# A change to a kernel

A Trainium2 kernel in raw Bass. Each change is traced through the code before it is run; then its result is given, and at the end why.

## The inputs

From the reference program:

~~~python
D_MODEL = 1024
BATCH = 1
SEQ = 256
DEPTH = 2
N_MIXERS = 2
N_RET = (DEPTH + 1) // 2
N_LRU = DEPTH // 2
RET_HEADS = D_MODEL // 256
RET_DK = 256
RET_DV = 2 * RET_DK
RET_QK_W = RET_HEADS * RET_DK
RET_V_W = RET_HEADS * RET_DV
RET_CHUNK = 128
ROPE_BASE = 10000.0
LRU_WIDTH = 1536
LRU_BLOCK = 256
LRU_BLOCKS = LRU_WIDTH // LRU_BLOCK
LRU_CONV = 4
LRU_C = 8.0
D_FF = ((8 * D_MODEL // 3 + 255) // 256) * 256
NORM_EPS = 1e-6
DEPTH_2 = 1
GRID_W = 64
CTX_LEN = 256
D_SSD = D_MODEL
SSD_HEADDIM = 64
SSD_HEADS = D_SSD // SSD_HEADDIM
SSD_GROUPS = 4
SSD_HEADS_PER_GROUP = SSD_HEADS // SSD_GROUPS
SSD_STATE = 128
CONV_W = 5
CHUNK = 128
CONV_DIM = D_SSD + 2 * SSD_GROUPS * SSD_STATE
D_FOURIER = D_MODEL // 2
FOURIER_GROUPS = 4
FOURIER_CH = D_FOURIER // FOURIER_GROUPS
D_MIX = D_SSD + D_FOURIER
D_PROJ = D_SSD + CONV_DIM + 2 * SSD_HEADS + D_FOURIER
N_EXPERT_GROUPS = 4
EXPERTS_PER_GROUP = 8
N_EXPERTS = N_EXPERT_GROUPS * EXPERTS_PER_GROUP
TOP_K_INNER = 2
def setup_inputs(seed=0):
    out = dict(first_inputs(seed))
    for name, value in second_inputs(seed + 1).items():
        if name != "x":
            out[name + "_2"] = value
    return out
def setup_inputs(seed=0):
    import zlib
    import numpy as np
    out = dict(_drawn_inputs(seed))
    spreads = {}
    factors = {'lru_gate_b': 14.461,
     'ctx_2': 4.232,
     'norm1_2': 2.885,
     'conv_b_2': 8.0,
     'd_skip_2': 200.0,
     'ssd_norm_2': 3.546,
     'b_rg_2': 21.957,
     'b_re_2': 18.345,
     'norm2_2': 3.251}
    for name, (base, spread) in spreads.items():
        noise = np.random.default_rng([zlib.crc32(name.encode()), seed]).standard_normal(out[name].shape)
        drawn = base * np.exp(spread * noise) if base else spread * noise
        out[name] = jnp.asarray(drawn.astype(out[name].dtype))
    for name, factor in factors.items():
        out[name] = (out[name] * factor).astype(out[name].dtype)
    return out
~~~

## The kernel

This version passes the check below. Parts that the changes do not touch are left out, as marked.

~~~python
from contextlib import ExitStack
import numpy as np
import concourse.bass as bass
from concourse import mybir
F32 = mybir.dt.float32
F32R = mybir.dt.float32r
I32 = mybir.dt.int32
ALU = mybir.AluOpType
ACT = mybir.ActivationFunctionType
AX_X = mybir.AxisListType.X
P = 128
T = 256
D = 1024
KD = D // P
EPS = 1e-6
HEADS, DK, DV = 4, 256, 512
# ... lines 17 to 23 left out
SH, SP_, SG_, SN = 16, 64, 4, 128
KX, KB = D // P, SG_ * SN // P
# ... lines 26 to 29 left out
NG, NJ, FE = 4, 8, 512
NE = NG * NJ
KE = FE // P
CAP = 64
# ... lines 34 to 36 left out
CHUNK = BPC * P
SPLIT = 3
RING = 6
ROT = 6
# ... lines 41 to 46 stand in the diff
        ("eps", 1), ("desc", NJ), ("forward", 1), ("backward", 1), ("fold", 2)]
VOFF, _n = {}, 0
for _name, _w in _VEC:
    VOFF[_name] = (_n, _w)
    _n += _w
NVEC = _n
# ... lines 53 to 80 left out
CHUNK_UNIT = [(UNIT_AT["ssd_b" if _name == "ctx_b" else _name, _i * BPC // BPU + (_name == "lru_out")], _i * BPC % BPU * P) for _name, (_f, _c) in CHUNK_AT.items()
# ... lines 82 to 107 left out
for _i in range(KL):
    if _i == KL // 2:
        _mod(5)
    _seq.append(("lru_gate", _i))
# ... lines 112 to 120 left out
for _m in range(KX):
    _seq.append(("ssd_xs", _m))
    _seq.append(("turn_b", _m) if _m < TURN_LAG else ("turn", _m - TURN_LAG))
# ... lines 124 to 136 left out
    for pair in range(SH // 2):
# ... lines 138 to 156 left out
def two_blocks(nc, a, out):
    ctx = ExitStack()
    with ctx:
# ... lines 160 to 165 left out
        def sem(name):
            return ctx.enter_context(nc.semaphore(name))
        ps = ctx.enter_context(nc.psum_tensor("ps", [P, 8, 512], F32))
        base = {}
        ring = [sb(f"ring{s}", [P, UNIT]) for s in range(RING)]
        X = sb("X", [P, KD, T])
# ... lines 172 to 175 left out
        vec = sb("vec", [P, NVEC])
# ... lines 177 to 182 left out
        small = sb("small", [P, 640])
# ... lines 184 to 186 left out
        HM = sb("HM", [P, 2 * KD, T])
        SQ = sb("SQ", [P, KD, T])
        work = sb("work", [P, 13888])
        H, M = HM[:, 0:KD, :], HM[:, KD:2 * KD, :]
# ... lines 191 to 202 left out
        def col(name, i=0, n=1, rows=P):
            return vec[0:rows, VOFF[name][0] + i:VOFF[name][0] + i + n]
# ... lines 205 to 233 left out
        sp4, nsp4 = small[:, 96:96 + KL], small[:, 108:108 + KL]
        lsp = at(120, 3, KL, of=small)
        half_bias = small[:, 504:504 + 2 * KL]
# ... lines 237 to 244 left out
        def xs_both(m):
            lo, hi = m % 4 * T, 1536 + m * T
            return at(lo, 2, hi - lo)[:, :, 0:T]
        xs_tok, b_tok = at(5632, 4, D), at(9728, 2, KB * P)
# ... lines 249 to 254 left out
        elog, sneg, stot = small[0:ND, 161:162], small[0:ND, 160:161], small[0:ND, 162:163]
        tok6 = at(256, 6, ND, of=small)
        xw = cut(ring[SLOT[DENSE - 1]][:, :], 4, D)
# ... lines 258 to 269 left out
        rstd_tok, dev_tok = small[:, 452:454], small[:, 454:456]
        shift_bias = small[:, 456:456 + NG + NE]
# ... lines 272 to 274 left out
        t_hi, t_lo = over("HM", KD * T, "t_hi", 2, D), over("work", 11600, "t_lo", 2, D)
# ... lines 276 to 281 left out
        gs, hs, hT = at(4800, FE), at(5312, FE), at(6848, KE, P)
        yp_hi, yp_lo = over("work", 5824, "yp_hi", D), over("HM", 0, "yp_lo", D)
        gcol = at(448, 2, 1, of=small)
# ... lines 285 to 290 left out
        s = {n: sem(n) for n in (
            "ld_vec", "rtok_full", "rtok_ready", "g_ready", "gate_hi", "gate_lo",  "ld_glob", "ld_ret", "ld_ssd", "ld_ctx", "ld_wdt", "ld_wfour", "ld_route", "four_hi_ready", "y_hi_ready", "y_lo_ready", "dev_ready", "rtk_ready", "bias_ready",
            "ones_set", "csil_zero", "csil_ready", "w_hi_ready", "w_lo_ready", "chunk_used", "in_hi_ready", "in_lo_ready",
            "sq_ready", "osq_ready", "osum_ready", "sum_ready", "silu_ready", "hid_ready", "gy_ready", "pool_ready", "pool_step", "stats_full", "rstd_ready", "scaled_ready", "h_ready", "x_ready", "rope_done",
            "on_ready", "omv_ready", "osd_ready", "pads_zero", "uc_ready", "tap_ready", "lsp_dve", "lsp_act", "a_ready",
            "th_ready", "lsq_arg", "lsq_ready", "g_done", "go_hi_ready", "go_ready", "mod_full", "wt_ready", "ctx_sum", "ctx_full", "ctx_dev", "ctx_rstd", "ctx_v", "ctx_w", "ctx_hi_ready", "ctx_lo_ready", "coef_ready", "wdt_hi_ready", "wdt_lo_ready", "center_ready", "x_mod",
# ... lines 297 to 303 stand in the diff
            if t >= ROT:
                pe.wait_ge(bank_read[t % ROT], t // ROT)
        def await_full(eng, t):
            eng.wait_ge(bank_full[t % ROT], t // ROT + 1)
# ... lines 308 to 328 left out
        def await_norm(eng, n):
# ... lines 330 to 338 left out
            else:
                eng.wait_ge(s["h_ready"] if kind == "h" else s["x_ready"], KD * (i + 1))
        block = ctx.enter_context(nc.Block())
        @block.sync
        def _(sp):
            sp.dma_start(vec[:, :], a["vec"]).then_inc(s["ld_vec"], 16)
            for j, piece in enumerate(("x", "w", "x", "w", "x", "x", "w", "w")):
                if piece == "x":
                    n = (0, None, 1, None, 2, 3)[j]
                    sp.dma_start(X[:, 2 * n:2 * n + 2, :], a["x"][:, 2 * n:2 * n + 2, :]).then_inc(x_in[n], 16)
                else:
                    n = (None, 0, None, 1, None, None, 2, 3)[j]
                    part = slice(n * CHUNK, (n + 1) * CHUNK)
                    sp.dma_start(ring[0][:, part], a["dense"][0][:, part]).then_inc(first_in[n], 16)
            for u in range(1, DENSE):
                if TURN[u]:
                    sp.wait_ge(slot_used[SLOT[u]], TURN[u])
                if u == DENSE - 1:
                    await_full(sp, TILE["state", SG_ - 1])
                sp.dma_start(ring[SLOT[u]][:, :], a["dense"][u]).then_inc(slot_full[SLOT[u]], 16)
            def load_expert(n, unit):
                i = EXPERT_SLOT[n]
                sp.dma_start(ring[i][:, :], a["experts"][bass.ds(unit, 1)].rearrange("u p n -> (u p) n")).then_inc(
                    slot_full[i], 16)
            def slot_free(k, r, turn):
                back = r * (EXPERT_UNITS // RING - (k == RING - 1)) + turn
                sp.wait_ge(slot_used[EXPERT_SLOT[k]], back + (DENSE_USES[EXPERT_SLOT[k]] + (k == HELD_SHIFT)))
            def expert_rest(r):
                with sp.Fori(0, EXPERT_UNITS // RING - 2) as b:
# ... lines 368 to 373 left out
            for n in range(RING):
                if EXPERT_SLOT[n] == PART_SLOT:
                    sp.wait_ge(s["h_ready"], KD)
                    first = 0
                    for x in (flat_cst, act2[:, :, :].rearrange("p a b -> p (a b)"), lr2[:, :, :].rearrange("p a b -> p (a b)")):
                        part = a["experts"][RING][:, first:first + x.shape[1]]
                        sp.dma_start(x, part).then_inc(s["held_in"], 16)
                        first += x.shape[1]
                    sp.wait_ge(s["chunk_used"], CHUNKS)
                else:
                    if EXPERT_SLOT[n] == FOUR_SLOT:
                        sp.wait_ge(s["chunk_used"], MIX0 + FG)
                    sp.wait_ge(slot_used[EXPERT_SLOT[n]], DENSE_USES[EXPERT_SLOT[n]])
                load_expert(n, n)
            expert_rest(0)
            sp.wait_ge(s["route_ready"], 1)
            n_rounds = sp.value_load(rounds[0:1, 0:1], min_val=1, max_val=T // CAP)
            with sp.If(n_rounds > 1):
                with sp.Fori(1, n_rounds) as r:
                    for n in range(RING):
# ... lines 394 to 401 stand in the diff
        def _(pool):
            steps = [0]
            def settle(x):
                x.then_inc(s["pool_step"], 1)
# ... lines 406 to 414 left out
            rstd2 = rstd[:, :].unsqueeze(1).to_broadcast([P, 2, T])
# ... lines 416 to 418 left out
            pool.dma_start(iota[:, :], a["glob"][:, 0:CAP]).then_inc(s["ld_glob"], 16)
            pool.dma_start(ident[:, :], a["glob"][:, CAP:CAP + P]).then_inc(s["ld_glob"], 16)
            pool.dma_start(upper[:, :], a["glob"][:, CAP + P:CAP + 2 * P]).then_inc(s["ld_glob"], 16)
# ... lines 422 to 424 left out
            pool.wait_ge(s["rstd_ready"], 5)
            for j in range(KL):
                await_read(pool, TILE["lru_u", j] if j < KL // 2 else TILE["lru_y", j - KL // 2])
                v = upad[:, 2 * j:2 * j + 2, LPAD:] if j < KL // 2 else gy[:, 2 * j - KL:2 * j - KL + 2, :]
                pool.tensor_tensor(out=v, in0=v, in1=rstd2, op=ALU.mult).then_inc(s["pool_ready"], 1)
            pool.wait_ge(s["sum_ready"], 4)
            pool.wait_ge(s["ld_ctx"], 16)
            settle(pool.tensor_tensor(out=sqc, in0=cx, in1=cx, op=ALU.mult))
# ... lines 433 to 436 left out
            for j in range(4):
                c2 = cx[:, 2 * j:2 * j + 2, :]
                pool.tensor_tensor(out=c2, in0=c2, in1=lnb.unsqueeze(1).to_broadcast([P, 2, T]), op=ALU.mult).then_inc(s["ctx_v"], 1)
# ... lines 440 to 451 left out
            for h in range(SH):
# ... lines 453 to 455 left out
                cg = c_lat[:, h // 4:h // 4 + 1, :].to_broadcast([P, 2, T])
                pool.tensor_tensor(out=cut(ce_at[h % 4], 2, T), in0=cut(act2[:, h % 2, :], 2, T), in1=cg, op=ALU.mult).then_inc(
                    s["ce_ready"], 1)
            for j in (1, 2):
# ... lines 460 to 465 stand in the diff
            def weights(name, i):
                u = UNIT_AT[name, i]
                await_unit(pe, u)
                if u:
                    left.append(slot_used[SLOT[u - 1]])
                return ring[SLOT[u]]
            def mm(o, l, r, start, stop, inc=None):
                i = pe.matmul(o, l, r, start=start, stop=stop)
                if left:
                    assert inc is None
                    i.then_inc(left.pop(), 1)
                elif inc is not None:
                    i.then_inc(inc, 1)
                return i
# ... lines 480 to 500 left out
            def chunk_end():
                if behind[0]:
                    left.append(s["chunk_used"])
                behind[0] = False
            def split_gemm(name, mtiles, ktiles, hi, lo, ready=None, tile=None, first_m=0, unit=weights):
                for m in range(first_m, mtiles):
# ... lines 507 to 509 left out
                    for c in range(ktiles):
# ... lines 511 to 521 left out
                        mm(o, wh, lo[:, c, :], False, False)
# ... lines 523 to 595 left out
            pe.wait_ge(s["rstd_ready"], 1)
# ... lines 597 to 782 left out
            def dft_tokens(g):
# ... lines 784 to 786 left out
                for n, (tau, part, tab) in enumerate(((0, 0, clx), (1, 0, clx), (0, 1, slx), (1, 1, slx))):
                    lo = tau * 256 + part * P
# ... lines 789 to 850 left out
            for kind, i in head_order():
# ... lines 852 to 866 left out
                else:
# ... lines 868 to 875 left out
                    for part in range(6):
                        for h in (2 * i, 2 * i + 1):
                            rows, lo = slice(h % 2 * SP_, (h % 2 + 1) * SP_), h % 4 * SP_
# ... lines 879 to 956 left out
            def keep_busy(bk, n):
                for _ in range(2 * n):
                    pe.matmul(ps[:, bk, 0:P], ones[:, :], ones[:, :], start=True, stop=True)
            def scatter(use0, n0, par, end=False):
                for part in range(4):
                    if end and part % 2 == 0:
                        pe.wait_ge(s["ylo_ready"], n_rounds * NE + part // 2)
                        pe.wait_ge(s["yp_ready"], n_rounds * NE + part // 2)
                    if end and part > 1:
                        pe.wait_ge(s["x_ready"], KD * 4 + 2 * (part - 1))
                    else:
                        pe.wait_ge(s["sc_free"], use0 + (n0 + max(part, 1) + 1))
                    for m in range(2):
                        c = 2 * part + m
                        o = ps[:, 6 + (n0 + part) % 2, m * T:(m + 1) * T]
# ... lines 972 to 974 left out
            def gather(tp, half, first):
                for c in range(4 * half, 4 * half + 4):
                    o = ps[:, first + c % 4 // 2, c % 2 * T:(c % 2 + 1) * T]
# ... lines 978 to 984 left out
            for half in range(2):
                for tau in range(2):
                    await_read(pe, TILE["t_tok", 2 * half + tau])
                if half == 0:
                    pe.wait_ge(s["eq_ready"], 1)
                gather(0, half, GATHER0[half])
            pe.wait_ge(s["route_ready"], 1)
            pe.wait_ge(s["moe_init"], 1)
            n_rounds = pe.value_load(rounds[0:1, 0:1], min_val=1, max_val=T // CAP)
            with pe.Fori(0, n_rounds) as r:
                def four_pairs(b, begin):
                    turns = r * (EXPERT_UNITS // BODY) + b
                    for n in range(4):
                        pair, tp, par = turns * 4 + n, n // 2, n % 2
# ... lines 999 to 1001 left out
                        def await_half(j):
                            k = position(j)
                            i = EXPERT_SLOT[k]
                            of_round = EXPERT_UNITS // RING - (k == RING - 1)
                            pe.wait_ge(slot_full[i], r * (16 * of_round) + b * (16 * BODY // RING)
                                       + 16 * (DENSE_USES[i] - (i == 0) + n + (first or j > 0)))
                            return ring[i]
                        def release_half(j):
                            left.append(slot_used[EXPERT_SLOT[position(j)]])
                        left.append(slot_used[EXPERT_SLOT[RING - 1 if second else HELD_SHIFT]])
                        for up in range(2):
                            if up:
                                pe.wait_ge(s["yp_ready"], pair * 2 + 1)
                                pe.wait_ge(s["ylo_ready"], pair * 2 + 1)
                                scatter(turns * 20, 5 * n, 1 - par)
                            for c in range(KD):
                                held = second and not up and c < 4
                                if held and c == 0:
                                    pe.wait_ge(s["held_in"], 48)
                                elif c % 4 == 0:
                                    w = await_half(2 * up + c // 4)
                                    if c and not (second and not up):
                                        release_half(2 * up)
                                if par == 0 and up == 0:
                                    pe.wait_ge(s["xg_ready"], turns * 16 + (8 * tp + c + 1))
                                for e in range(2):
                                    lo = par * P + e * CAP
                                    mm(ps[e * CAP:(e + 1) * CAP, up, :], xg[:, tp, c, lo:lo + CAP],
# ... lines 1030 to 1032 left out
                            release_half(2 * up + 1)
                        pe.wait_ge(s["sc_free"], turns * 20 + (5 * n + 5))
                        for tau in range(2):
                            i = pe.transpose(ps[:, 6 + (5 * n + 4) % 2, tau * P:(tau + 1) * P],
                                             SGb[:, tp, tau, par * P:(par + 1) * P], ident[:, :])
                        i.then_inc(s["sc_full"], 1)
                        pe.wait_ge(s["sel_ready"], turns * 2 + (tp + 2))
                        gather(1 - tp, par, 2)
                        pe.wait_ge(s["hs_ready"], pair + 1)
                        for c in range(KE):
# ... lines 1043 to 1065 stand in the diff
            steps = [0]
            def fn(o, i, f, inc=None, **kw):
                x = act.activation(o, i, f, **kw)
                if inc is not None:
                    x.then_inc(inc, 1)
                return x
            def settle(x):
                x.then_inc(s["act_step"], 1)
                steps[0] += 1
                act.wait_ge(s["act_step"], steps[0])
            def read(t, o, f=ACT.Copy, cols=512, **kw):
                await_full(act, t)
                fn(o, bank(t)[:, 0:cols], f, bank_read[t % ROT], **kw)
            def pairs(v, j):
                return v[:, 2 * j:2 * j + 2, :].rearrange("p a b -> p (a b)")
            def squares(src, ready):
# ... lines 1082 to 1088 stand in the diff
                settle(fn(lnb[:, :], ps[:, bk, 0:T], ACT.Ln, scale=1.0 / D, bias=col("eps")))
                fn(rstd[:, :], lnb[:, :], ACT.Exp, s["rstd_ready"], scale=-0.5)
            def mixer_last(name):
                t = TILE[name, 3]
                fn(pairs(M, 3), bank(t), ACT.Copy, bank_read[t % ROT])
# ... lines 1094 to 1100 stand in the diff
                        if i:
                            act.wait_ge(s["x_ready"], KD * (i - 1) + c + 1)
                        else:
                            act.wait_ge(x_in[j], 16)
                        fn(in_hi[:, c, :], X[:, c, :], ACT.Identity, s["in_hi_ready"], scale=col("norm_g", 2 * i * KD + c))
                        if i == 0 and c == 2 * j and j < 3:
                            weights_hi(j + 1)
                    fn(pairs(sq2, j), pairs(X, j), ACT.Square, s["sq_ready"])
# ... lines 1109 to 1113 left out
                inv_rms(2 * i)
# ... lines 1115 to 1117 left out
                read(TILE["mod", i], act2[:, i % 2, :])
            def mixer_out(name, before=None):
                for j in range(4):
                    t = TILE[name, j]
# ... lines 1122 to 1128 stand in the diff
                        fn(pairs(M, j), bank(t), ACT.Copy, bank_read[t % ROT])
            def x_after(i):
                return lambda j: act.wait_ge(s["x_ready"], KD * i + 2 * j + 2)
            chunk = [0]
            def weights_hi(upto):
                for n in range(chunk[0], upto):
                    u, lo = CHUNK_UNIT[n]
# ... lines 1136 to 1145 left out
                    fn(part_hi(n)[:, :], ring[SLOT[u]][:, lo:lo + CHUNK], ACT.Copy, s["w_hi_ready"])
                chunk[0] = max(chunk[0], upto)
            def input_hi(i):
                for c in range(KD):
                    act.wait_ge(s["h_ready"], KD * i + c + 1)
                    fn(in_hi[:, c, :], H[:, c, :], ACT.Copy, s["in_hi_ready"])
                act.wait_ge(s["in_lo_ready"], KD * (i + 1))
            act.wait_ge(s["ones_set"], 1)
            fn(small[:, 501:502], ones[:, 0:1], ACT.Identity)
# ... lines 1155 to 1157 left out
            fn(csil[:, :, 0:2], cut(col("c", 0, 2 * KD), KD, 2), ACT.Silu, s["csil_ready"])
# ... lines 1159 to 1162 left out
            for j in range(8):
# ... lines 1164 to 1169 left out
                if j == 2:
                    act.wait_ge(s["lsp_dve"], 2)
                    fn(lsp[:, 2, :], lsp[:, 1, :], ACT.Ln, s["lsp_act"])
# ... lines 1173 to 1182 left out
            def deviation(h):
                for j in (2 * h, 2 * h + 1):
                    act.wait_ge(s["omv_ready"], j + 1)
                    fn(osd[:, j:j + 1], omv[:, j, 1:2], ACT.Sqrt, s["osd_ready"], bias=col("eps"))
# ... lines 1187 to 1199 left out
            def ffn(layer):
                for j in range(KF // 2):
                    weights_hi(chunks_by(f"ffn_in{layer}", 2 * j))
                    if layer and j == 4:
                        act.wait_ge(s["ctx_full"], 1)
                        fn(lnb, ps[:, STAT, T:2 * T], ACT.Sqrt, s["ctx_dev"], scale=1.0 / D, bias=col("eps"))
# ... lines 1206 to 1213 left out
            def first_tap(j):
                act.wait_ge(s["pool_ready"], j + 1)
                for i in (2 * j, 2 * j + 1):
                    fn(uc[:, i, :], upad[:, i, 0:T], ACT.Identity, s["tap_ready"], scale=col("lconv_w", i), bias=col("lconv_b", i))
# ... lines 1218 to 1255 left out
            def root(k):
                act.wait_ge(s["lsq_arg"], k + 1)
                u4 = uc[:, 4 * k:4 * k + 4, :].rearrange("p a b -> p (a b)")
                fn(u4, u4, ACT.Sqrt, s["lsq_ready"], scale=0.25)
# ... lines 1260 to 1279 left out
            root(2)
            third_hi(1)
            weights_hi(lo0 + 3)
            third_hi(2)
            weights_hi(lo0 + 6)
# ... lines 1285 to 1291 stand in the diff
            mod_read(10)
            mod_read(11)
            s0 = CHUNK_AT["ctx_b"][0]
            def square_of(j):
                act.wait_ge(s["x_ready"], KD * 3 + 2 * j + 2)
                fn(pairs(sq2, j), pairs(X, j), ACT.Square, s["sq_ready"])
            def center(t, dsts, kinds):
                await_full(act, t)
                for n, (o, m) in enumerate(zip(dsts, kinds)):
                    fn(o, bank(t)[:, n * T:(n + 1) * T], ACT.Identity, s["center_ready"], scale=col("conv_w", CPAD * 16 + m),
                       bias=col("conv_b", m))
            def center_both(m):
                t = TILE["ssd_xs", m]
                await_full(act, t)
                fn(xs_both(m), cut(bank(t), 2, T), ACT.Identity, s["center_ready"], scale=col("conv_w", CPAD * 16 + m),
                   bias=col("conv_b", m))
# ... lines 1308 to 1327 left out
            inv_rms(8)
# ... lines 1329 to 1341 left out
            for m in range(KX):
# ... lines 1343 to 1348 left out
                if m == 4:
                    act.wait_ge(s["dt_dve"], 1)
                    fn(dtb, dtb, ACT.Exp, s["dt_act"], scale=-1.0)
                    fn(elog, col("a_log", rows=ND), ACT.Exp, s["dt_act"])
                if m == 5:
                    act.wait_ge(s["dt_dve"], 2)
                    fn(dta, dtc, ACT.Ln, s["dt_act"])
# ... lines 1356 to 1422 left out
            for h in range(SH):
# ... lines 1424 to 1441 left out
                    act.wait_ge(s["ce_ready"], h - 1)
                fn(act2[:, h % 2, :], bank(t), ACT.Exp, bank_read[t % ROT])
                if h % 2 == 0:
                    act.wait_ge(s["rl_ready"], h // 2 + 1)
# ... lines 1446 to 1461 stand in the diff
                fn(pairs(SQ, j), pairs(X, j), ACT.Square, s["sq_ready"])
            act.wait_ge(s["rtok_full"], 2)
            fn(dev_tok, ps[:, STAT, T:T + 2], ACT.Sqrt, s["dev_ready"], scale=1.0 / D, bias=col("eps"))
            def token_rows(j):
# ... lines 1466 to 1469 left out
                half, tau = j // 2, j % 2
                fn(t_hi[:, tau, half * 512:(half + 1) * 512], bank(t), ACT.Copy, s["thi_ready"], scale=rstd_tok[:, tau:tau + 1])
# ... lines 1472 to 1479 left out
            def gathered(tp, half, first, count):
                for n in range(2):
                    act.wait_ge(s["gath_full"], count + (n + 1))
                    for m in range(2):
                        c = 4 * half + 2 * n + m
                        fn(xg[:, tp, c, :], ps[:, first + n, m * T:(m + 1) * T], ACT.Identity, s["xg_ready"],
# ... lines 1486 to 1489 left out
            n_rounds = act.value_load(rounds[0:1, 0:1], min_val=1, max_val=T // CAP)
            with act.Fori(0, n_rounds) as r:
                with act.Fori(0, EXPERT_UNITS // BODY) as b:
                    turns = r * (EXPERT_UNITS // BODY) + b
                    for n in range(4):
                        pair, tp, par = turns * 4 + n, n // 2, n % 2
                        act.wait_ge(s["gu_full"], pair * 2 + 1)
                        fn(gs, ps[:, 0, :], ACT.Silu, s["gs_ready"])
# ... lines 1498 to 1510 stand in the diff
            def settle(x):
                x.then_inc(s["dve_step"], 1)
                steps[0] += 1
                dve.wait_ge(s["dve_step"], steps[0])
            def tt(o, x, y, op, inc=None):
                i = dve.tensor_tensor(out=o, in0=x, in1=y, op=op)
                if inc is not None:
                    i.then_inc(inc, 1)
                return i
            def ts(o, x, s1, op0, s2=None, op1=None, inc=None):
                i = dve.tensor_scalar(o, x, s1, s2, op0, op1) if op1 is not None else dve.tensor_scalar(o, x, s1, None, op0)
                if inc is not None:
                    i.then_inc(inc, 1)
                return i
            def stt(o, x, sc, y, op0, op1, inc=None):
                i = dve.scalar_tensor_tensor(out=o, in0=x, scalar=sc, in1=y, op0=op0, op1=op1)
                if inc is not None:
                    i.then_inc(inc, 1)
                return i
            MUL, ADD, SUB, MAX, EQ = ALU.mult, ALU.add, ALU.subtract, ALU.max, ALU.is_equal
            def log1p_begin(w, o):
                settle(ts(w, w, 1.0, SUB))
# ... lines 1533 to 1541 left out
            def weights_lo(upto):
                for n in range(chunk[0], upto):
                    u, lo = CHUNK_UNIT[n]
                    dve.wait_ge(s["w_hi_ready"], n + 1)
                    tt(part_lo(n)[:, :], ring[SLOT[u]][:, lo:lo + CHUNK], part_hi(n)[:, :].bitcast(F32), SUB,
                       s["w_lo_ready"])
                chunk[0] = max(chunk[0], upto)
            def normed(n, src, dst, gain=None):
                dve.wait_ge(s["rstd_ready"], n + 1)
                for c in range(KD):
                    if gain is None:
                        tt(dst(c), src(c), rstd[:, :], MUL, s["scaled_ready"])
                    else:
                        stt(dst(c), src(c), gain(c), rstd[:, :], MUL, MUL, s["h_ready"])
            rstd2 = rstd[:, :].unsqueeze(1).to_broadcast([P, 2, T])
            def output_squares(i, lo):
                for j in (1, 2):
                    lo(j)
# ... lines 1560 to 1562 left out
            def scaled_output(j):
                m2 = M[:, 2 * j:2 * j + 2, :]
                settle(tt(m2, m2, rstd2, MUL))
            def residual_of(i, c):
                stt(X[:, c, :], M[:, c, :], gain_of(2 * i + 1)(c), X[:, c, :], MUL, ADD, s["x_ready"])
# ... lines 1568 to 1570 left out
            def remainder(i, c):
                dve.wait_ge(s["in_hi_ready"], KD * i + c + 1)
                stt(in_lo[:, c, :], X[:, c, :], gain_of(2 * i)(c), in_hi[:, c, :].bitcast(F32), MUL, SUB, s["in_lo_ready"])
            def next_input(i, name):
                first = CHUNK_AT[name][0]
                dve.wait_ge(s["rstd_ready"], 2 * i)
# ... lines 1577 to 1612 left out
            for j in range(8):
                t = TILE["g", j]
                weights_lo(chunks_by("ret_g", j))
                dve.wait_ge(s["rstd_ready"], 1)
# ... lines 1617 to 1671 left out
            def gate_lo(h):
                for tau in range(2):
                    t = TILE[f"t{h}", tau]
                    dve.wait_ge(s["gate_hi"], 2 * h + tau + 1)
                    hi, lo = (x[:, 4 * h:4 * h + 4, tau * P:(tau + 1) * P] for x in (sg_hi, sg_lo))
# ... lines 1677 to 1692 left out
            def ffn(layer):
                for j in range(KF // 2):
# ... lines 1695 to 1702 left out
                    if j == 0:
                        dve.wait_ge(s["mod_full"], 3 if layer == 0 else 10)
                        dve.wait_ge(s["rstd_ready"], 4 * layer + 3)
# ... lines 1706 to 1769 left out
            dve.wait_ge(s["rstd_ready"], 8)
            s0 = CHUNK_AT["ctx_b"][0]
            def taps(t, dsts, srcs, kinds):
                order = [kk for kk in range(CONV) if kk != CPAD]
                for kk in order:
                    d = kk - CPAD
                    lo, hi = max(0, -d), T - max(0, d)
# ... lines 1777 to 1899 left out
            def masked(g):
# ... lines 1901 to 1904 left out
                bk, o = bank(t), cbx[:, g % 2]
# ... lines 1906 to 1943 left out
            dve.wait_ge(s["rstd_ready"], 10)
# ... lines 1945 to 1962 left out
            dve.reciprocal(rstd_tok, dev_tok).then_inc(s["rtk_ready"], 1)
# ... lines 1964 to 2004 left out
            def token_rest(j):
                t = TILE["t_tok", j]
                dve.wait_ge(s["thi_ready"], j + 1)
                half, tau = j // 2, j % 2
# ... lines 2009 to 2020 left out
            for tau in range(2):
                i = ts(pP[:, tau], cut(pos1[:, tau, :], NE // 4, 4), 1.0, SUB)
            settle(i)
            iota8 = iota[:, :].unsqueeze(1).to_broadcast([P, 8, CAP])
            def scatter_add(use0, n0, end=False):
                for part in range(4):
                    dve.wait_ge(s["sc_full"], use0 + (n0 + part + 1))
                    for m in range(2):
                        c = 2 * part + m
                        stt(X[:, c, :], ps[:, 6 + (n0 + part) % 2, m * T:(m + 1) * T], mod[:, 5 * KD + c, 0:1], X[:, c, :], MUL,
                            ADD, s["x_ready"] if end else s["sc_free"] if m else None)
            def whole(x, lo):
                return x.rearrange("p a b -> p (a b)")[:, bass.ds(lo, 8)].unsqueeze(2).to_broadcast([P, 8, CAP])
            def select(lo, tp, count):
                pc, gc = whole(posP, lo), whole(gateP, lo)
                sel = cut(S2[:, tp, :, :].rearrange("p a b -> p (a b)"), 8, CAP)
                tt(sel, iota8, pc, EQ, s["eq_ready"])
                dve.wait_ge(s["eq_ready"], count)
                tt(cut(SGb[:, tp, :, :].rearrange("p a b -> p (a b)"), 8, CAP), sel.bitcast(F32), gc, MUL, s["sel_ready"])
            tt(cut(S2[:, 0, :, :].rearrange("p a b -> p (a b)"), 8, CAP), iota8, whole(posP, 0), EQ, s["eq_ready"])
# ... lines 2041 to 2044 left out
            settle(ts(r2(15), r2(14), 1.0, ADD))
# ... lines 2046 to 2056 left out
            settle(reduce(rt[:, 22, 0:1], ps[:, STAT, T:T + NE], MAX))
            for tau in range(2):
                i = ts(gP[:, tau], cut(gw[:, tau, :], NE // 4, 4), 1.0, MUL)
            settle(i)
            ts(posP[:, NE // 4, :], posP[:, 0, :], float(CAP), SUB)
            settle(dve.tensor_copy(gateP[:, NE // 4, :], gateP[:, 0, :]))
            settle(ts(rt[:, 22, 1:2], rt[:, 22, 0:1], float(CAP), ALU.is_gt, 1.0, ADD))
            for n in range(2, T // CAP):
                settle(stt(rt[:, 22, 1:2], rt[:, 22, 0:1], float(CAP * n), rt[:, 22, 1:2], ALU.is_gt, ADD))
            dve.tensor_copy(rounds[:, 0:1], rt[:, 22, 1:2]).then_inc(s["route_ready"], 1)
            dve.wait_ge(s["route_ready"], 1)
            ts(rt[:, 23, 0:1], rt[:, 22, 0:1], 1.0, MUL, inc=s["moe_init"])
            dve.wait_ge(s["eq_ready"], 1)
            tt(cut(SGb[:, 0, :, :].rearrange("p a b -> p (a b)"), 8, CAP),
               cut(S2[:, 0, :, :].rearrange("p a b -> p (a b)"), 8, CAP).bitcast(F32), whole(gateP, 0), MUL, s["sel_ready"])
            dve.memset(yp_hi[:, :].bitcast(F32), 0.0).then_inc(s["yp_ready"], 1)
            dve.memset(yp_lo[:, :].bitcast(F32), 0.0).then_inc(s["ylo_ready"], 1)
            dve.memset(SGt[:, 0, :].bitcast(F32), 0.0).then_inc(s["sc_free"], 1)
            dve.memset(SGt[:, 1, :].bitcast(F32), 0.0).then_inc(s["sc_free"], 1)
            n_rounds = dve.value_load(rounds[0:1, 0:1], min_val=1, max_val=T // CAP)
            with dve.Fori(0, n_rounds) as r:
                with dve.Fori(0, EXPERT_UNITS // BODY) as b:
                    turns = r * (EXPERT_UNITS // BODY) + b
                    for n in range(4):
                        pair, tp, par = turns * 4 + n, n // 2, n % 2
# ... lines 2082 to 2084 left out
                        dve.wait_ge(s["gs_ready"], pair + 1)
                        dve.wait_ge(s["gu_full"], pair * 2 + 2)
                        tt(hs, gs, ps[:, 1, :], MUL, s["hs_ready"])
                        dve.wait_ge(s["sc_full"], turns * 20 + (5 * n + 5))
                        weighted = ps[:, 6 + (5 * n + 4) % 2, 0:T]
                        dve.tensor_reduce(gcol[:, par, :], weighted, AX_X, ADD).then_inc(s["gcol_ready"], 1)
                        ts(SGt[:, par, :], weighted, 0.0, ALU.is_gt, inc=s["sc_free"])
                        for half in range(2):
                            part = slice(half * 512, (half + 1) * 512)
                            dve.wait_ge(s["yp_ready"], pair * 2 + (2 + half))
                            stt(yp_lo[:, part], ps[:, 4 + half, :], gcol[:, par, :], yp_hi[:, part].bitcast(F32), MUL, SUB,
                                s["ylo_ready"])
                dve.wait_ge(s["sel_ready"], (r + 1) * (NE // 4) + 1)
                ts(posP.rearrange("p a b -> p (a b)"), posP.rearrange("p a b -> p (a b)"), float(CAP), SUB,
# ... lines 2099 to 2105 stand in the diff
        x = np.concatenate([x, np.zeros((P, n * UNIT - x.shape[1]), x.dtype)], 1)
    return x.reshape(P, n, UNIT).transpose(1, 0, 2)
def _blocks(w, tiles=None):
    kt, mt = w.shape[0] // P, w.shape[1] // P
# ... lines 2110 to 2133 left out
def _constants():
# ... lines 2135 to 2159 left out
    glob = np.concatenate([np.tile(np.arange(CAP, dtype=f), (P, 1)), np.eye(P, dtype=f),
                           np.triu(np.ones((P, P), f), 1)], 1)
    return ret, ssd, glob
def _layout(i):
    one = {n: np.asarray(x) for n, x in i.items()}
    wr = one["ret_w_in"][0]
    lo = 2 * HEADS * DK
# ... lines 2167 to 2170 left out
    for u in range(2):
        x = gate[:, 3 * u:3 * u + 3].reshape(2, 3, 2, P, 2, P)
        gate_units.append(_units(x.transpose(3, 1, 0, 4, 2, 5).reshape(P, -1)))
    wi = one["w_in_2"][0]
    z0, x0 = 0, D
    b0 = x0 + D
# ... lines 2177 to 2179 left out
    parts = {
        "mod": np.concatenate([_units(_rows(one["w_mod_2"][0][:, i * 512:(i + 1) * 512]).reshape(P, -1)) for i in range(MODS)]),
        "ret_q": _blocks(wr[:, 0:D]), "ret_k": _blocks(wr[:, D:lo]), "ret_g": _outer_blocks(wr[:, lo + hv:]),
        "ret_v": np.concatenate([_units(_rows(wr[:, lo + h * DV:lo + (h + 1) * DV]).reshape(P, -1)) for h in range(HEADS)]),
# ... lines 2184 to 2198 left out
    vec = np.zeros((P, NVEC), np.float32)
# ... lines 2200 to 2241 left out
~~~

## The check

Each version is built for the chip and then run in the instruction-level simulator with its race detector on. The run must end, and the outputs must be finite and agree with the reference within bounds. A version can fail by a data race, a semaphore race, a deadlock, NaN or inf, wrong values, a read of memory that it has not written, or a refusal by the build. The simulator fills memory that was never written with NaN and refuses most reads of bytes that still belong to an earlier tile.

## Change 1, to the kernel above

~~~diff
--- before.py
+++ after.py
@@ -41,6 +41,7 @@
 STAT, MODB = 6, 7
 STRIP = 32
 MODS = 12
+NORM_TABLES = "natural_log_exp_and_others"
 _VEC = [("norm_g", 8 * KD), ("lconv_w", LCONV * KL), ("lconv_b", KL), ("lgate_b", 2 * KL), ("a_param", KL),
         ("b_mod", 6 * KD), ("norm1", KD), ("conv_w", CONV * 16), ("conv_b", 16), ("d_skip", KD), ("ssd_norm", KD),
         ("norm2", KD), ("final", KD), ("c", 2 * KD), ("b_route", NG + NE), ("dt_bias", 1), ("a_log", 1),
@@ -297,7 +298,7 @@
             "dt_dve", "dt_act", "dt_ready", "xw_ready", "xd_ready", "rl_ready", "cl_ready", "ce_ready", "dec_ready",
             "m_ready", "y_ready", "exp_arg", "exp_ready", "msk_ready", "count_full", "route_ready", "moe_init",
             "eq_ready", "sel_ready", "gath_full", "xg_ready", "sc_full", "sc_free", "gu_full", "gs_ready",
-            "hs_ready", "ht_full", "ht_ready", "y_full", "yp_ready", "ylo_ready", "thi_ready", "gcol_ready", "out_done", "held_in", "dve_step", "act_step")}
+            "hs_ready", "ht_full", "ht_ready", "y_full", "yp_ready", "ylo_ready", "thi_ready", "gcol_ready", "out_done", "held_in", "dve_step", "act_step", "gain_ready", "last_dve", "last_pool")}
         def bank(t):
             return ps[:, t % ROT, :]
         def await_room(pe, t):
@@ -394,8 +395,11 @@
                         slot_free(n, r, 0)
                         load_expert(n, n)
                     expert_rest(r)
-            for j in range(4):
-                sp.wait_ge(s["h_ready"], KD + 2 * j + 2)
+            for j in (0, 1, 3, 2):
+                if j == 3:
+                    sp.wait_ge(s["last_pool"], 1)
+                else:
+                    sp.wait_ge(s["last_dve"], j + 1)
                 sp.dma_start(out[:, 2 * j:2 * j + 2, :], H[:, 2 * j:2 * j + 2, :]).then_inc(s["out_done"], 16)
             sp.wait_ge(s["out_done"], 64)
         @block.gpsimd
@@ -460,6 +464,9 @@
                 pool.wait_ge(s["sq_ready"], 4 * 6 + j + 1)
                 settle(pool.tensor_tensor(out=SQ[:, 0:2, :], in0=SQ[:, 0:2, :], in1=SQ[:, 2 * j:2 * j + 2, :], op=ALU.add))
             pool.tensor_tensor(out=SQ[:, 0, :], in0=SQ[:, 0, :], in1=SQ[:, 1, :], op=ALU.add).then_inc(s["sum_ready"], 1)
+            pool.wait_ge(s["gain_ready"], KD)
+            pool.wait_ge(s["rstd_ready"], 11)
+            pool.tensor_tensor(out=H[:, 6:8, :], in0=H[:, 6:8, :], in1=rstd2, op=ALU.mult).then_inc(s["last_pool"], 1)
         @block.tensor
         def _(pe):
             left = []
@@ -1043,23 +1050,33 @@
                             i = pe.transpose(ps[:, 0, c * P:(c + 1) * P], hs[:, c * P:(c + 1) * P], ident[:, :])
                         i.then_inc(s["ht_full"], 1)
                         pe.wait_ge(s["ht_ready"], pair + 1)
-                        for c in range(KE):
-                            if c % 2 == 0:
-                                w = await_half(4 + c // 2)
-                                if c:
-                                    release_half(4)
+                        def down(c, half, w):
+                            for e in range(2):
+                                lo = (2 * e + c % 2) * D + half * 512
+                                mm(ps[e * CAP:(e + 1) * CAP, 4 + half, :], hT[:, c, e * CAP:(e + 1) * CAP],
+                                   w[:, lo:lo + 512], c == 0, c == KE - 1,
+                                   s["y_full"] if e == 1 and c == KE - 1 else None)
+                        if n < 3:
+                            for c in range(KE):
+                                if c % 2 == 0:
+                                    w = await_half(4 + c // 2)
+                                    if c:
+                                        release_half(4)
+                                for half in range(2):
+                                    down(c, half, w)
+                        else:
+                            w2 = [await_half(4)]
                             for half in range(2):
-                                for e in range(2):
-                                    lo = (2 * e + c % 2) * D + half * 512
-                                    mm(ps[e * CAP:(e + 1) * CAP, 4 + half, :], hT[:, c, e * CAP:(e + 1) * CAP],
-                                       w[:, lo:lo + 512], c == 0, c == KE - 1,
-                                       s["y_full"] if e == 1 and c == KE - 1 and half == 1 else None)
+                                for c in range(KE):
+                                    if c == 2 and half == 0:
+                                        w2.append(await_half(5))
+                                    if c == 2 and half == 1:
+                                        release_half(4)
+                                    down(c, half, w2[c // 2])
                 four_pairs(0, True)
                 with pe.Fori(1, EXPERT_UNITS // BODY) as b:
                     four_pairs(b, False)
-            keep_busy(1, 3)
             scatter(n_rounds * (5 * NE // 2), 0, 1, True)
-            keep_busy(1, 3)
             norm_sums(squares_of_input(7), 0)
         @block.scalar
         def _(act):
@@ -1082,7 +1099,11 @@
                 for j in range(4):
                     ready(j)
                     fn(pairs(SQ, j), pairs(src, j), ACT.Square, s["sq_ready"])
-            def inv_rms(n, bk=STAT):
+            def load_norm_tables():
+                act.preload_act_table_set(NORM_TABLES)
+            def inv_rms(n, bk=STAT, loaded=False):
+                if not loaded:
+                    load_norm_tables()
                 act.wait_ge(s["stats_full"], n + 1)
                 if n:
                     await_norm(act, n - 1)
@@ -1094,7 +1115,7 @@
             def next_input(i, name, units):
                 first = CHUNK_AT[name][0]
                 if i:
-                    inv_rms(2 * i - 1)
+                    inv_rms(2 * i - 1, loaded=True)
                     mixer_last(OUTPUTS[i - 1])
                 for j in range(4):
                     for c in (2 * j, 2 * j + 1):
@@ -1122,7 +1143,7 @@
                     if before is not None:
                         before(j)
                     if j == 3:
-                        fn(small[:, 500:501], col("eps"), ACT.Ln)
+                        load_norm_tables()
                     await_full(act, t)
                     fn(pairs(SQ, j), bank(t), ACT.Square, s["osq_ready"])
                     if j < 3:
@@ -1285,7 +1306,7 @@
             mixer_out("lru_out", lambda j: weights_hi(lo0 + 7 + j))
             next_input(3, "ffn_in1", (8, 9))
             ffn(1)
-            inv_rms(7)
+            inv_rms(7, loaded=True)
             mixer_last(OUTPUTS[3])
             act.wait_ge(s["ld_wdt"], 16)
             fn(wdt_hi[:, :, :], wdt[:, :, :], ACT.Copy, s["wdt_hi_ready"])
@@ -1446,16 +1467,17 @@
                 fn(dm, dm, ACT.Exp, s["dec_ready"], scale=-1.0 if h % 2 == 0 else 1.0)
                 if h >= 7 and h % 4 == 3:
                     y_square(h // 4 - 1)
+            load_norm_tables()
             y_square(3)
             weights_hi(MIX0 + 3)
-            inv_rms(9)
-            fn(dev_tok, vec[:, 0:2], ACT.Sqrt)
+            inv_rms(9, loaded=True)
             weights_hi(MIX0 + 4)
             for c in range(KX):
                 act.wait_ge(s["h_ready"], c + 1)
                 fn(y_hi[:, c, :], xs_lat[:, c, :], ACT.Copy, s["y_hi_ready"])
                 if c in (1, 3):
                     weights_hi(MIX0 + 5 + c // 2)
+            fn(dev_tok, vec[:, 0:2], ACT.Sqrt)
             for j in range(4):
                 weights_hi(min(CHUNKS, MIX0 + 10 + j))
                 await_read(act, TILE["mix_out", j])
@@ -1498,13 +1520,14 @@
                         act.wait_ge(s["ht_full"], pair + 1)
                         fn(hT[:, :, :].rearrange("p a b -> p (a b)"), ps[:, 0, :], ACT.Copy, s["ht_ready"])
                         gathered(1 - tp, par, 2, turns * 8 + (2 * n + 4))
-                        act.wait_ge(s["y_full"], pair + 1)
                         act.wait_ge(s["gcol_ready"], pair + 1)
                         for half in range(2):
+                            act.wait_ge(s["y_full"], pair * 2 + (half + 1))
                             fn(yp_hi[:, half * 512:(half + 1) * 512], ps[:, 4 + half, :], ACT.Copy, s["yp_ready"],
                                scale=gcol[:, par, :])
+            load_norm_tables()
             squares(X, x_after(4))
-            inv_rms(10, 0)
+            inv_rms(10, 0, loaded=True)
         @block.vector
         def _(dve):
             steps = [0]
@@ -2099,7 +2122,14 @@
                    inc=s["moe_init"])
                 dve.wait_ge(s["moe_init"], r + 2)
             scatter_add(n_rounds * (5 * NE // 2), 0, True)
-            normed(10, lambda c: X[:, c, :], lambda c: H[:, c, :], lambda c: col("final", c))
+            dve.wait_ge(s["x_ready"], KD * 5)
+            for c in range(KD):
+                ts(H[:, c, :], X[:, c, :], col("final", c), MUL, inc=s["gain_ready"])
+            dve.wait_ge(s["gain_ready"], KD)
+            dve.wait_ge(s["rstd_ready"], 11)
+            for j in range(3):
+                h2 = H[:, 2 * j:2 * j + 2, :]
+                tt(h2, h2, rstd2, MUL, s["last_dve"])
 def _units(x):
     n = -(-x.shape[1] // UNIT)
     if n * UNIT != x.shape[1]:
~~~

### Trace

1. Hunks in order.
 - Constant `NORM_TABLES`.
 - Semaphores `gain_ready`, `last_dve`, `last_pool`.
 - Sync: the output order becomes 0, 1, 3, 2 with new waits.
 - Pool: a final multiply of `H[:, 6:8, :]` by `rstd2`.
 - PE: the down projection is rewritten (banks 4 and 5, `hT`, halves 4 and 5), `y_full` rises twice per pair, and two `keep_busy(1, 3)` calls go.
 - ACT: `preload_act_table_set` replaces a dummy Ln; a dummy Sqrt into `dev_tok` moves; `y_full` is waited per half.
 - DVE: the final norm splits into a gain pass into `H` and a `rstd2` pass over pairs 0 to 2.

2. `y_full` counts. `down` increments when `e == 1 and c == KE - 1`, for each half. Pair 0 gives 1 (half 0) and 2 (half 1); pair 7 gives 15 and 16; the last pair of one round, 15, gives 31 and 32. ACT waits `pair * 2 + (half + 1)`: 1, 2; 15, 16; 31, 32. All match. PE is the only producer, and matmuls complete in program order, so the value for half 0 covers both experts and all four c in bank 4.

3. Does the `mm` assertion fire, since an `inc` with a nonempty `left` is refused? For n < 3, `release_half(4)` is appended at c = 2 and popped by the first matmul of c = 2; the increments come at c = 3. For n = 3, half 0 appends nothing; anything left over from `release_half(3)` is popped by c = 0, e = 0 at the latest. In half 1 the append at c = 2 is popped by e = 0. At both `y_full` matmuls `left` is empty. No assertion.

4. Can n = 3 hang at `await_half(5)`, taken before `release_half(4)`? The old code also called `await_half(4 + c // 2)` at c = 2 before the append, and the release rode a matmul after that wait. So the load of half 5 never depended on that release. The release now rides half 1, c = 2, after the last read of `w2[0]` (half 1, c = 1), so the reload cannot overwrite live weights. One release per pair remains, and the `slot_used` totals are unchanged.

5. Accumulation for n = 3: bank 4 takes c = 0 to 3, then bank 5 takes c = 0 to 3. Expert 0 writes partitions 0 to 63 and expert 1 writes 64 to 127, so their groups are in different quadrants. The Trainium skill's PSUM page says `first_mm` clears one bank over only the quadrants written, so neither expert nor half clears another's bits. Weight columns `(2 * e + c % 2) * D + half * 512` with `w2[c // 2]` select the same data as before.

6. Does ACT reading bank 4 meet a PE write? After the half 0 increment PE writes bank 5 only. The next pair's scatter uses banks 6 and 7, and before it PE waits `yp_ready` and `ylo_ready` at `pair * 2 + 1`, meaning all earlier halves are consumed. DVE reads bank 4 after `yp_ready` reaches `pair * 2 + 2`, thus after ACT's read of it. The banks stay apart.

7. Is `yp_hi` overwritten too early now that ACT starts at half 0? Its earlier reader on PE is the previous pair's scatter, which stands in this pair's `up == 1` part, ahead of the down matmuls. DVE's earlier read is covered because PE waited `ylo_ready` at `pair * 2 + 1` before that scatter. `gcol_ready` needs `gs_ready` at `pair + 1`, `gu_full` at `pair * 2 + 2` and `sc_full` at 5n + 5, all raised before the down matmuls; taking it before `y_full` makes no cycle.

8. End scatter: parts 0 and 1 wait both semaphores at `n_rounds * NE`; with one round that is 32 = 1 (memset) + 30 + 1, half 0 of the last pair. Parts 2 and 3 wait 33. ACT may be writing half 1 of `yp_hi` during parts 0 and 1, but those cover chunks 0 to 3, the first 512 columns. `keep_busy` held no wait and no increment. `norm_sums` uses bank 0, whose last ACT read (the `hT` copy) was awaited through `ht_ready`.

9. Final gain pass: `H` is `HM[:, 0:KD, :]` and `yp_lo` sits at HM offset 0 with 1024 columns, that is `H` chunks 0 to 3. DVE used to wait for `rstd_ready` 11; now it waits only `x_ready` at 40. Could PE still be reading `yp_lo`? `scatter_add(..., True)` waits `sc_full` for part 3 before its X updates, and PE raises that once part 3's output is ready; the lines with the increment are left out, but DVE reads that PSUM result after the same wait. In-order matmul completion puts all scatter reads earlier. Closed.

10. `x_ready` count: `end` adds 8 on top of `KD * 4`, giving 40 = `KD * 5`, which matches and also orders DVE's own read of X. ACT squares X at the same time, read against read. `gain_ready` reaches 8 after eight writes; DVE waits for 8 before the in-place multiply, which supplies the semaphore that the Trainium skill's VectorE page requires for a same-engine read after write.

11. Pool: it waits `gain_ready` 8 and `rstd_ready` 11, then multiplies chunks 6 and 7 in SBUF. `rstd2` is defined in the Pool body and again in the DVE body, shape [P, 2, T], matching `H[:, 6:8, :]`. DVE's `rstd2` multiply writes chunks 0 to 5 only. `rstd` is written by `inv_rms(10, 0)`, the eleventh increment. No PSUM operand on Pool.

12. Output: j = 0 waits `last_dve` 1, j = 1 waits 2, j = 3 waits `last_pool` 1, j = 2 waits `last_dve` 3. DVE increments three times for pairs 0, 1, 2. Four DMAs make 64. The removed `h_ready` increments were for the old output waits of `KD + 2 * j + 2`; the other printed `h_ready` waits are at counts met earlier (`c + 1`, `KD`), and `input_hi`'s call sites are not printed.

13. Values: the products are still `X * final` and then `* rstd`, and each chunk gets gain and rstd once. Any difference is at most rounding-level.

14. Activation tables: the dummy Ln wrote only `small[:, 500:501]`, outside the printed named views. The set holds exp and ln. The build puts a load before each activation that needs one, so a preload earlier than some Silu or Sqrt is no hazard by itself. The dummy Sqrt into `dev_tok` still precedes the real Sqrt, with ACT's wait on `rtok_full` 2 between them, and `dev_ready` rises only on the real one. Whether the builder takes the preload call is not shown; its argument is a set name listed by the Trainium skill's ScalarE page.

15. Semaphore number: three more are added to roughly 110 named ones and a few dozen indexed ones, below the 256 on the core, of which some are reserved.

16. Weighing: no fault was found. The riskiest new access is DVE's early write of `H` over `yp_lo`, closed by `dve.wait_ge(s["sc_full"], use0 + (n0 + part + 1))` at part 3 with `dve.wait_ge(s["x_ready"], KD * 5)`. The remaining doubt is the table preload call and the unprinted aliases. The forecast is a pass.

Verdict before the run: it passes the check (chance of passing: 88 in 100).

### Result

The version passed the check.

## Why change 1 passed

A near version failed with a data race:

~~~text
RaceCondition: Single-core race (core 0)
READ(X) without proper synchronization with prior op WRITE(X) which is DVE instruction #1206, but this READ is only synchronized with DVE instructions through #1205.
[cut]
~~~

From that version to this one:

~~~diff
--- before.py
+++ after.py
@@ -2123,4 +2123,5 @@
                 dve.wait_ge(s["moe_init"], r + 2)
             scatter_add(n_rounds * (5 * NE // 2), 0, True)
+            dve.wait_ge(s["x_ready"], KD * 5)
             for c in range(KD):
                 ts(H[:, c, :], X[:, c, :], col("final", c), MUL, inc=s["gain_ready"])
~~~

The easiest place to break is the final gain pass. `scatter_add(n_rounds * (5 * NE // 2), 0, True)` ends with DVE writes of `X[:, c, :]`, and DVE then reads the same chunks in `ts(H[:, c, :], X[:, c, :], col("final", c), MUL, inc=s["gain_ready"])`. The line `dve.wait_ge(s["x_ready"], KD * 5)` keeps this right: the end pass adds 8 to `KD * 4` = 32, so 40 means that all eight writes have completed.

The near version lacks only that line. Its message reports a READ(X) against DVE instruction #1206, a WRITE(X), with synchronization only through #1205. The message does not name the reader's engine, but the removed line is a wait on DVE alone, and ACT's squares of X keep their own waits, so the reader is a gain read. The writer is one of the end-pass writes of chunks 4 to 7, which no earlier wait covers. PE's waits in the end scatter reach at most `KD * 4 + 2 * (part - 1)` = 36, so `sc_full` vouches for the writes of chunks 0 to 3 and not for those of chunks 4 to 7.

The deciding rule is the Trainium skill's VectorE page: the DRAIN does not make a same-engine read-after-write safe, and a semaphore does. The message agrees. In the earlier kernel, `normed` waited `rstd_ready` 11, which followed ACT's squares of X and their waits up to `x_ready` 40; moving the gain ahead of that wait removed this cover. Chip behaviour is not run.

The trace in hindsight. The forecast was right. Step 10 decided it: it counts 32 + 8 = 40 and says that the wait orders DVE's own read of X. Step 16 placed the main risk in `yp_lo` instead, though it cited the `x_ready` line too.

Step 12 is false in "the other printed `h_ready` waits are at counts met earlier (`c + 1`, `KD`)": `await_norm` also prints a wait at `KD * (i + 1)`, and its arguments are left out.

Step 9 rested in part on the unprinted `sc_full` increment, step 14 on the builder taking the preload call, and step 15 on a guessed number of indexed semaphores. The pass settles the build doubts and, for the simulated run, the ordering ones.

To carry over. When a Vector pass is moved ahead of a cross-engine wait, check whether that wait also ordered it behind the same engine's last writes of its input, and recount the semaphore that must now do so.
